# A change to a kernel

A Trainium2 kernel in raw Bass. Each change is traced through the code before it is run; then its result is given, and at the end why.

## The inputs

From the reference program:

~~~python
D_MODEL = 1024
BATCH = 1
SEQ = 256
DEPTH = 2
DEC_BATCH = 8
DEC_SEQ = 8
PAST_LEN = 256
PAGE_SIZE = 128
N_EVEN = (DEPTH + 1) // 2
N_ODD = DEPTH // 2
MOBA_HEADS = 8
MOBA_HEAD_DIM = 64
MOBA_BLOCK = 256
MOBA_TOPK = 3
QUERY_BLOCK = 128
ROPE_THETA = 10000.0
HG_HEADS = 4
HG_DK = 128
HG_DV = 128
HG_CHUNK = 64
LRU_WIDTH = D_MODEL
LRU_HEADS = 4
LRU_BLOCK = LRU_WIDTH // LRU_HEADS
CONV_WIDTH = 4
LRU_C = 8.0
N_GROUPS = 4
EXPERTS_PER_GROUP = 4
N_EXPERTS = N_GROUPS * EXPERTS_PER_GROUP
EXPERT_TOPK = 2
EXPERT_FF = D_MODEL // 2
NORM_EPS = 1e-6
MOBA_WIDTH = MOBA_HEADS * MOBA_HEAD_DIM
HG_KEY_WIDTH = HG_HEADS * HG_DK
HG_VAL_WIDTH = HG_HEADS * HG_DV
EVEN_SPLITS = (MOBA_WIDTH, 2 * MOBA_WIDTH, 3 * MOBA_WIDTH,
               3 * MOBA_WIDTH + HG_KEY_WIDTH,
               3 * MOBA_WIDTH + 2 * HG_KEY_WIDTH,
               3 * MOBA_WIDTH + 2 * HG_KEY_WIDTH + HG_VAL_WIDTH)
EVEN_IN_WIDTH = 3 * MOBA_WIDTH + 2 * HG_KEY_WIDTH + 2 * HG_VAL_WIDTH
~~~

The reference program's inputs, by name, type and shape:

~~~text
x_prompt: float32 [1, 256, 1024]
x_sample: float32 [8, 8, 1024]
c_prompt: float32 [1, 1024]
c_sample: float32 [8, 1024]
cache_k: float32 [1, 20, 128, 8, 64]
cache_v: float32 [1, 20, 128, 8, 64]
state_hgrn: float32 [1, 8, 4, 128, 128]
state_conv: float32 [1, 8, 3, 1024]
state_lru: float32 [1, 8, 1024]
page_table: int32 [8, 2]
ada_w: float32 [2, 1024, 6144]
ada_b: float32 [2, 6144]
norm_mix: float32 [2, 1024]
norm_ffn: float32 [2, 1024]
norm_final: float32 [1024]
w_in_even: float32 [1, 1024, 3584]
w_out_even: float32 [1, 1024, 1024]
hg_lower_bounds: float32 [2, 512]
hg_norm_w: float32 [1, 128]
w_in_odd: float32 [1, 1024, 2048]
conv_w: float32 [1, 4, 1024]
conv_b: float32 [1, 1024]
lru_wa: float32 [1, 4, 256, 256]
lru_ba: float32 [1, 1024]
lru_wx: float32 [1, 4, 256, 256]
lru_bx: float32 [1, 1024]
lru_lambda: float32 [1, 1024]
w_out_odd: float32 [1, 1024, 1024]
router_group_w: float32 [2, 1024, 4]
router_group_b: float32 [2, 4]
router_expert_w: float32 [2, 1024, 16]
router_expert_b: float32 [2, 16]
moe_w1: float32 [2, 16, 1024, 512]
moe_w3: float32 [2, 16, 1024, 512]
moe_w2: float32 [2, 16, 512, 1024]
~~~

## The kernel

This version passes the check below. Parts that the changes do not touch are left out, as marked.

~~~python
import itertools
from contextlib import ExitStack
import numpy as np
import concourse.bass as bass
from concourse import mybir
P = 128
D = 1024
DT = D // P
NP_TOK, NS_SEQ, S_LEN = 256, 8, 8
NS_TOK = NS_SEQ * S_LEN
T = NP_TOK + NS_TOK
NSEQ = 1 + NS_SEQ
TT = 3
TROWS = (128, 128, 64)
# ... lines 15 to 28 left out
EPS = 1e-6
# ... lines 30 to 44 left out
N_F, N_Q, N_I, N_G, N_QKV, N_TURN, N_MAIN = 0, 4, 8, 11, 15, 24, 30
# ... lines 46 to 79 left out
SLOT, ROUND = _slots()
def _places():
    main, ada = [], []
    for n, (first, _) in enumerate(_early()):
        (ada if first % 1 else main).append(AT_EVEN + n)
    return main, ada + [AT_EVEN + 7 + ADA_EARLY + i for i in range(BESIDE - ADA_EARLY)]
AT_MAIN, AT_BESIDE = _places()
assert len(SLOT) == N_PIECES
C_ADAB = 0
C_NMIX = C_ADAB + 96
C_NFFN = C_NMIX + 16
C_NFIN = C_NFFN + 16
C_LB = C_NFIN + 8
C_HGW = C_LB + 8
C_CONVW = C_HGW + 1
C_CONVB = C_CONVW + 32
C_BA = C_CONVB + 8
C_BX = C_BA + 8
C_LAM = C_BX + 8
N_COLS = C_LAM + 8
K_ID = 0
K_COS = K_ID + P
K_SIN = K_COS + TT * DH
K_MP = K_SIN + TT * DH
K_MS = K_MP + 384
K_M8 = K_MS + 256
# ... lines 106 to 113 stand in the diff
RW = 32
ALU = mybir.AluOpType
ACT = mybir.ActivationFunctionType
F32 = mybir.dt.float32
AX = mybir.AxisListType.X
class Chain:
    def __init__(self, eng, sem):
        self.eng, self.sem, self.n, self.it, self.per = eng, sem, 0, None, 0
    def enter(self, it, per):
        self.it, self.per, self.start = it, per, self.n
    def leave(self, trips):
        assert self.n - self.start == self.per, (self.n - self.start, self.per)
        self.n, self.it = self.start + self.per * trips, None
    def __call__(self, ins):
        ins.then_inc(self.sem, 1)
        self.n += 1
        self.eng.wait_ge(self.sem, self.n if self.it is None else self.it * self.per + self.n)
def build(nc, I, O):
    ctx = ExitStack()
    with ctx:
        sems = {}
        def sem(name):
            if name not in sems:
                sems[name] = ctx.enter_context(nc.semaphore(name))
            return sems[name]
        def sb(name, *shape, dt=F32):
            return ctx.enter_context(nc.sbuf_tensor(name, list(shape), dt))
        SCR = 23200
        scr = sb("scr", P, SCR)
        ring = [sb(f"ring{s}", P, PIECE) for s in range(RING)] + [scr[:, SCR - PIECE * i:SCR - PIECE * (i - 1)] for i in (2, 1)]
        wada = [r[:, :].rearrange("p (k c n) -> p k c n", k=2, c=4) for r in ring]
        w8 = [r[:, :].rearrange("p (k n) -> p k n", k=8) for r in ring]
        wab = [r[:, :].rearrange("p (e k n) -> p e k n", e=2, k=4) for r in ring]
        wab2 = [r[:, :].rearrange("p (e f n) -> p e f n", e=2, f=2) for r in ring]
        hT = sb("hT", P, DT, T)
        uT = sb("uT", P, DT, T)
        tmp = sb("tmp", P, DT, T)
# ... lines 151 to 156 stand in the diff
        stat = sb("stat", P, 64)
        rstd = sb("rstd", P, T)
        rw = sb("rw", P, 2, DT, RW)
        sb9 = sb("sb9", RW + NSEQ, 2, 20)
        sbt = sb("sbt", P, 2, TT, 20)
        rb = sb("rb", 1, 2, 20)
        over_i = sb("over_i", 1, 1, dt=mybir.dt.int32)
        most_i = sb("most_i", 1, 2, dt=mybir.dt.int32)
        pages = sb("pages", 1, 2 * NS_SEQ, dt=mybir.dt.int32)
        banks = ctx.enter_context(nc.psum_tensor("banks", [P, 8, 512], F32))
        ps = [banks[:, b, :] for b in range(8)]
        sadd = sb("sadd", P, 2, NS_TOK)
        def carve(at, *shape):
            n = int(np.prod(shape))
            assert at + n <= SCR, (at, n)
            v = scr[:, at:at + n]
            if len(shape) == 1:
                return v
            names = "abcd"[:len(shape)]
            return v.rearrange(f"p ({' '.join(names)}) -> p {' '.join(names)}",
                               **{c: s for c, s in zip(names, shape)})
        ident = const[:, K_ID:K_ID + P]
        q = carve(0, HG, T)
        f = carve(1280, HG, T)
        W = [carve(2560, HG, T), carve(3840, HG, T)]
        pre = carve(5120, HG, T)
# ... lines 183 to 215 left out
        rcol = stat[:, 48:51]
# ... lines 217 to 219 left out
        srow = carve(2560, D)
# ... lines 221 to 231 left out
        lsp = sb("lsp", P, 7, DT)
# ... lines 233 to 254 left out
        utok = carve(7424, TT, D)
# ... lines 256 to 261 left out
            return mods[:, l, 24 * w:24 * w + 8, :]
        def gate(s):
            l, w = s // 2, s % 2
            return mods[:, l, 24 * w + 16:24 * w + 24, :]
        def row_bank(g):
            return 2 if g in (1, 2, 3) else 6
        def turn_bank(g):
            return 3 if g in (1, 2, 3) else 7
        block = ctx.enter_context(nc.Block())
        @block.sync
        def _(sp):
            def load(n, src, dst=None):
                s, r = SLOT[n], ROUND[n]
                if r >= 1:
                    sp.wait_ge(sem(f"piece_used{s}"), r)
                sp.dma_start(ring[s][:, :] if dst is None else dst[s], src).then_inc(sem(f"piece_in{s}"), 16)
            halves = [r[:, :].rearrange("p (e n) -> p e n", e=2) for r in ring]
            def experts(l, apart):
                at = AT_MOE[l]
                for p in range(NPAIR):
                    for i in range(6):
                        if p == 0 and i == 2:
                            for name, n in apart:
                                sp.wait_ge(sem(name), n)
                        load(at + 6 * p + i, I["ew"][l, 2 * p:2 * p + 2, i, :, :].rearrange("e p n -> p e n"), halves)
                sp.wait_ge(sem("over_ready"), l + 1)
                most = sp.value_load(most_i[0:1, l:l + 1], min_val=0, max_val=NE - 1)
# ... lines 289 to 294 stand in the diff
            experts(0, (("res0_ps", 1), ("kv_stored", 64)))
            for n in range(AT_ODD, AT_MOE[1]):
                load(n, I["w"][n - MOE_PIECES, :, :])
            experts(1, (("odd_mix_ready", 2), ("ends_stored", 32)))
        @block.gpsimd
# ... lines 300 to 305 stand in the diff
            pool.wait_ge(sem("pages_in"), 16)
            for s in range(4):
                if s == 1:
                    pool.wait_ge(sem("supd_ps"), 2 * HG)
                if s == 2:
                    pool.wait_ge(sem("hgrn_stored"), 16 * HG)
                if s == 3:
                    pool.wait_ge(sem("turned_ev"), N_MAIN - N_TURN)
                    pool.wait_ge(sem("kv_stored"), 64)
                for b in (2 * s, 2 * s + 1):
                    for g in range(PAST_PAGES):
                        pg = pool.value_load(pages[0:1, 2 * b + g:2 * b + g + 1], min_val=0, max_val=N_PHYS - 1)
                        for dst, src in ((past_k[b][g], I["kT"]), (past_v[b][g], I["v"])):
                            pool.dma_start(dst, src[bass.ds(pg, 1), :, :].rearrange("o p n -> p (o n)"))\
                                .then_inc(sem(f"past_in{s}"), 16)
            pool.wait_ge(sem("kv_stored"), 64)
            pool.wait_ge(sem("h_ready"), 2 * DT)
            pool.dma_start(hist, I["convT"]).then_inc(sem("hist_in"), 16)
            pool.dma_start(lru0, I["lruT"]).then_inc(sem("hist_in"), 16)
            pool.wait_ge(sem("ends_ready"), 2)
            pool.dma_start(O["lruT"], ends).then_inc(sem("ends_stored"), 16)
            pool.dma_start(O["convT"], cst).then_inc(sem("ends_stored"), 16)
            pool.wait_ge(sem("hgrn_stored"), 16 * HG)
# ... lines 329 to 340 stand in the diff
                    elif n >= 1:
                        e.wait_ge(sem("h_ready"), DT * (n - 1) + m + 1)
                        if n == 1 and m == 0:
                            e.wait_ge(sem("hgrn_stored"), 16 * HG)
                    e.activation(sq[:, m, :], hT[:, m, :], ACT.Square).then_inc(sem("sq_ready"), 1)
# ... lines 346 to 354 stand in the diff
                    e.activation(rms, rstd[:, :], ACT.Exp, scale=0.5).then_inc(sem("rms_ready"), 1)
# ... lines 356 to 369 stand in the diff
                e.wait_ge(sem("lr_ev"), 5 * l + 5)
            def shift_prompt():
                e.wait_ge(sem("gain_ready"), 1)
                e.wait_ge(sem("h_scaled"), 1)
                for m in range(1, DT, 2):
                    e.activation(uT[:, m, 0:NP_TOK], tmp[:, m, 0:NP_TOK], ACT.Identity, scale=gain[:, 0, m, 0:1],
                                 bias=shift(0)[:, m, 0:1]).then_inc(sem("u_odd"), 1)
            def weights(l, n):
                dst, src = ((rt[:, :, 4:8], rt[:, :, 0:4]), (rt[:, :, 41:42], rt[:, :, 40:41]))[n]
                e.wait_ge(sem("rexp_in"), 2 * l + n + 1)
                e.activation(dst, src, ACT.Exp).then_inc(sem("rexp_out"), 1)
            def dense(l):
                def pair(p, it=None):
                    base = 8 * p if it is None else it * 16 + 8 * p
                    for k in range(8):
                        e.wait_ge(sem(f"h1_ps{l}"), base + k + 1)
                        if it is not None or 8 * p + k >= 2:
                            e.wait_ge(sem(f"h1_used{l}"), base + k - 1)
                        e.activation(sig[:, k % 2, :], ps[k % 2][:, 0:T], ACT.Sigmoid).then_inc(sem(f"sg_ready{l}"), 1)
                for p in range(2):
                    pair(p)
                with e.Fori(1, NPAIR // 2) as it:
                    for p in range(2):
                        pair(p, it)
            def routed(l):
                for q in range(JOBS):
# ... lines 396 to 411 left out
            def experts(l):
                for n in range(6):
                    t, d0 = n // 2, 512 * (n % 2)
                    if n == 4:
                        weights(l, 0)
                    e.wait_ge(sem("utok_ps"), 6 * l + n + 1)
                    e.activation(utok[0:TROWS[t], t, d0:d0 + 512], ps[n % 4][0:TROWS[t], :], ACT.Copy,
                                 scale=rcol[0:TROWS[t], t:t + 1]).then_inc(sem("utok_ev"), 1)
                weights(l, 1)
                gathered(l, 0)
                e.wait_ge(sem("over_ready"), l + 1)
                over = e.value_load(over_i[0:1, 0:1], min_val=0, max_val=T)
                with e.If(over > 0):
                    dense(l)
                with e.Else():
                    routed(l)
            def gelu(i):
                e.wait_ge(sem("gelu_in"), i + 1)
                e.activation(gt[:, 4 * i:4 * i + 4, :], gt[:, 4 * i:4 * i + 4, :], ACT.Tanh).then_inc(sem("gelu_out"), 1)
            def root(i):
                e.wait_ge(sem("om_ready"), i + 1)
                e.activation(t1[:, 4 * i:4 * i + 4, :], t1[:, 4 * i:4 * i + 4, :], ACT.Sqrt).then_inc(sem("root_ready"), 1)
            def ada_row(g):
                e.wait_ge(sem("ada_ps"), g + 1)
                if g >= 2:
                    e.wait_ge(sem("ada_turned"), g)
# ... lines 438 to 443 stand in the diff
            e.activation(stat[:, 8:12], stat[:, 12:16], ACT.Sigmoid).then_inc(sem("lb_ready"), 1)
            for h in range(HG):
                e.wait_ge(sem("main_ps"), N_F + h + 1)
                e.activation(f[:, h, :], ps[(N_F + h) % 2][:, 0:T], ACT.Sigmoid).then_inc(sem("f_ev"), 1)
            for n0, dst in ((N_Q, q), (N_G, g)):
                for h in range(HG):
                    if n0 == N_G and h == 2:
                        ada_row(1)
                    e.wait_ge(sem("main_ps"), n0 + h + 1)
                    e.activation(dst[:, h, :], ps[(n0 + h) % 2][:, 0:T], ACT.Sigmoid).then_inc(sem("gate_ready"), 1)
            ada_row(2)
            ada_row(3)
            for t, rows in enumerate(TROWS):
                e.wait_ge(sem("o_ps"), t + 1)
                e.activation(sqo[:, :, P * t:P * t + rows],
                             ps[4 + t][:, 0:HG * rows].rearrange("p (h n) -> p h n", h=HG), ACT.Square)\
                    .then_inc(sem("osq_ready"), 1)
            def store_tokens(name, n, src):
                e.wait_ge(sem("main_ev"), n + 3 - N_Q)
                e.dma_start(O[name][0:256, :].rearrange("(t p) n -> p t n", p=P), src[:, 0:2, :]).then_inc(sem("kv_stored"), 16)
                e.dma_start(O[name][256:T, :], src[0:64, 2, :]).then_inc(sem("kv_stored"), 16)
            store_tokens("k", N_QKV + 3, ktk)
            store_tokens("v", N_QKV + 6, vtok)
# ... lines 467 to 473 stand in the diff
                w, t = (n - N_TURN) // 3, n % 3
                rows = TROWS[t]
                e.wait_ge(sem("main_ps"), n + 1)
                e.copy(qkT[:, w, :, P * t:P * t + rows], ps[n % 2][:, :].rearrange("p (a n) -> p a n", a=4)[:, :, 0:rows])\
                    .then_inc(sem("turned_ev"), 1)
                if n >= N_MAIN - HG:
                    h = n - N_MAIN + HG
                    e.wait_ge(sem("supd_ev"), 2 * h + 2)
                    e.dma_start(O["hgrn"][:, :, h, :], S_END[:, :, h, :]).then_inc(sem("hgrn_stored"), 16)
            def spread_out(s):
                e.wait_ge(sem("spv_used"), s + 1)
                if s >= 1:
                    e.wait_ge(sem("spvT_ps"), s)
                e.copy(pvs, ps[4][:, :]).then_inc(sem("spv_row"), 1)
            def turned_weights(u):
                e.wait_ge(sem("pT_ps"), u + 1)
                if u >= HEADS + 2:
                    e.wait_ge(sem("spv_used"), u - HEADS - 1)
                elif u >= 2:
                    e.wait_ge(sem("ppv_ps"), u - 1)
                if u < HEADS:
                    e.copy(pT[:, u % 2, :], ps[2 + u % 2][:, 0:384]).then_inc(sem("pT_ready"), 1)
                else:
                    e.copy(pT[:, u % 2, 0:256], ps[2 + u % 2][:, 0:256])
                    e.copy(pT[0:64, u % 2, 256:384], ps[2 + u % 2][0:64, 256:384]).then_inc(sem("pT_ready"), 1)
            for u in range(UNITS):
# ... lines 500 to 502 left out
                for i, (lo, hi) in enumerate(((0, 128), (128, 384)) if u < HEADS else ((0, 320),)):
                    e.activation(sc[:, u % 2, lo:hi], sc[:, u % 2, lo:hi], ACT.Exp, bias=sm[:, u % 2, i:i + 1],
# ... lines 505 to 521 left out
            e.copy(srow[seqs, 512:D], ps[3][seqs, :]).then_inc(sem("bias_ev"), 1)
# ... lines 523 to 525 left out
            for h in range(4):
                for i in range(4):
                    dst, b, m = (rT, iT)[i // 2], (C_BA, C_BX)[i // 2], 2 * h + i % 2
                    e.wait_ge(sem("lru_ready"), 4 * h + i + 1)
                    e.activation(dst[:, m, :], ps[4 + i][:, 0:T], ACT.Sigmoid,
                                 bias=cols[:, b + m:b + m + 1]).then_inc(sem("lru_ev"), 1)
                if h % 2:
                    half = slice(2 * h - 2, 2 * h + 2)
                    e.wait_ge(sem("lru_ev"), 4 * h + 4)
                    for m in range(half.start, half.stop):
                        e.activation(aT[:, m, :], rT[:, m, :], ACT.Exp, scale=lsp[:, 5, m:m + 1])
                    for m in range(half.start, half.stop):
                        e.activation(t1[:, m, :], rT[:, m, :], ACT.Tanh, scale=lsp[:, 6, m:m + 1])\
# ... lines 539 to 555 left out
        def _(pe):
# ... lines 557 to 586 left out
            def project(at, src, name, n0=0, u_of=None, banks=(0, 1, 2, 3), l=None):
                piece(at)
                for m in range(4):
# ... lines 590 to 592 left out
                    last = group(ps[banks[n % 4]][:, 0:T],
                                 [(w8[SLOT[at]][:, k, P * m:P * m + P], src[:, k, :]) for k in range(DT)],
# ... lines 595 to 633 left out
            def ada_product(g, j):
# ... lines 635 to 638 left out
                for k in range(2):
                    for c in range(4):
                        ins = mm(ps[row_bank(g)][CW * c:CW * c + CW, :], cT[:, 2 * j + k, :], wada[SLOT[n]][:, k, c, :],
# ... lines 642 to 653 left out
            pe.wait_ge(sem("ones_ready"), 1)
            norm(0)
            pe.wait_ge(sem("cT_in"), 16)
            for j in range(4):
                ada_product(0, j)
            pe.wait_ge(sem("const_in"), 16)
# ... lines 660 to 751 left out
            def turn_tokens(n):
                src, t = (qtok, ktk)[(n - N_TURN) // 3], n % 3
                rows, bank = TROWS[t], main_bank(n)
                for p in range(PAIRS):
                    last = pe.transpose(bank[:, P * p:P * p + rows], src[0:rows, t, P * p:P * p + P], ident[0:rows, 0:rows])
# ... lines 757 to 805 left out
            pe.wait_ge(sem("oln_ready"), 1 + len(HEAD_3))
# ... lines 807 to 852 left out
                if s == 0:
                    pe.wait_ge(sem("ppv_ev"), PAIRS - 1)
                else:
                    pe.wait_ge(sem("spv_row"), s)
                for g in range(PAST_PAGES):
                    for e in range(2):
                        mm(ps[4][64 * e:64 * e + 64, :], pT[:, s % 2, P * g + 64 * e:P * g + 64 * e + 64],
                           past_v[2 * s + e][g], start=(g == 0), stop=False)
                for e in range(2):
                    last = mm(ps[4][64 * e:64 * e + 64, :], pT[0:NS_TOK, s % 2, 256 + 64 * e:320 + 64 * e],
                              vtok[0:NS_TOK, 2, :], start=False, stop=True)
                last.then_inc(sem("spv_used"), 1)
            def values(u):
                pe.wait_ge(sem("pT_ready"), u + 1)
                if u < HEADS:
                    prompt_values(u)
                else:
                    sample_values(u - HEADS)
            def turn_out(s):
                pe.wait_ge(sem("spv_row"), s + 1)
                if s == 0:
                    pe.wait_ge(sem("ppv_ev"), PAIRS)
                else:
                    pe.wait_ge(sem("spv_ev"), s)
                for p in range(PAIRS):
                    last = pe.transpose(ps[5][:, P * p:P * p + P], pvs[:, P * p:P * p + P], ident)
# ... lines 879 to 885 stand in the diff
                        mm(o, shift(2 * l + 1)[:, m, :], rw[:, l, m, 0:20], start=(m == 0), stop=False)
                    last = mm(o, ones[0:1, 0:NSEQ], rb[0:1, l, :], start=False, stop=True)
                last.then_inc(sem("bias_ps"), 1)
            def biases_out():
                pe.wait_ge(sem("bias_ev"), 1)
                mm(ps[7][:, 0:40], ones[RW:RW + 1, :], sb9[RW:RW + 1, :, :].rearrange("p l n -> p (l n)"), start=True, stop=True)
                mm(ps[7][0:NS_TOK, 64:104], const[seqs, K_OH:K_OH + NS_TOK], sb9[seqs, :, :].rearrange("p l n -> p (l n)"),
                   start=True, stop=True).then_inc(sem("bias_ps"), 1)
            def shift_rows(l, half, bank):
                for i in range(4):
                    last = mm(ps[bank][seqs, P * i:P * i + P], shift(2 * l + 1)[:, 4 * half + i, :], ident, start=True, stop=True)
                last.then_inc(sem("bias_ps"), 1)
            def out_first(m):
                if m == 0:
                    piece(AT_EVEN_OUT)
                    pe.wait_ge(sem("hgrn_done"), 1)
                    pe.wait_ge(sem("ada_ev"), 6)
                elif m == 1:
                    pe.wait_ge(sem("mask_done"), UNITS)
                elif m == 3:
                    pe.wait_ge(sem("pT_ready"), UNITS - 1)
                group(ps[OUT_BANK[m]][:, 0:T], [(w_out[:, k, P * m:P * m + P], mixT[:, k, :]) for k in range(4, DT)],
                      final=False)
            for n in range(UNITS + 3):
                if n < UNITS:
                    scores(n)
# ... lines 912 to 932 left out
            def lr_product(l, m):
# ... lines 934 to 937 left out
                mm(ps[5][0:RW, 0:T], rw[:, l, m, :], uT[:, m, :], start=(m == 0), stop=(m == DT - 1))
# ... lines 939 to 1026 left out
            def slots(l):
# ... lines 1028 to 1031 left out
                tri = const[:, K_TRI:K_TRI + P]
# ... lines 1033 to 1230 left out
        def _(v):
# ... lines 1232 to 1241 left out
            def norm(n):
# ... lines 1243 to 1246 left out
                elif n == 0:
                    v.wait_ge(sem("rstd_ready"), 1)
                    tt(tmp[:, :, :], hT[:, :, :], over(rstd[:, :], DT, 1), MUL).then_inc(sem("h_scaled"), 1)
                    v.wait_ge(sem("h_scaled"), 1)
                else:
                    v.wait_ge(sem("rstd_ready"), 3)
                    for c in range(4):
                        x = uT[:, 2 * c:2 * c + 2, :]
                        tt(x, x, over(rstd[:, :], 2, 1), MUL).then_inc(sem("y_ready"), 1)
# ... lines 1256 to 1271 left out
            def gained(n, m):
                v.wait_ge(sem("h_ready"), DT * (n - 1) + m + 1)
                if n in (1, 3):
                    ts(uT[:, m, 0:NP_TOK], hT[:, m, 0:NP_TOK], gain[:, n, m, 0:1], None, MUL)
                    tt(bt(uT[:, m, NP_TOK:T]), bt(hT[:, m, NP_TOK:T]), over(gain[:, n, m, 1:NSEQ], S_LEN), MUL)\
                        .then_inc(sem("g_ready"), 1)
                elif n == 4:
                    last = ts(uT[:, m, :], hT[:, m, :], cols[:, C_NFIN + m:C_NFIN + m + 1], None, MUL)
                    if m == DT - 1:
                        step(last)
                else:
                    ts(uT[:, m, 0:NP_TOK], hT[:, m, 0:NP_TOK], gain[:, n, m, 0:1], None, MUL)
            def gained_sample(n):
                tt(bt3(uT[:, :, NP_TOK:T]), bt3(hT[:, :, NP_TOK:T]), over(gain[:, n, :, 1:NSEQ], S_LEN, 3), MUL)
            def residual(n, name, banks=(0, 1, 2, 3)):
                for m in range(DT):
# ... lines 1288 to 1291 left out
                    src = ps[banks[m % 4]]
                    step(tt(bt(sadd[:, m % 2, :]), bt(src[:, NP_TOK:T]), over(gate(n)[:, m, 1:NSEQ], S_LEN), MUL))
                    stt(hT[:, m, 0:NP_TOK], src[:, 0:NP_TOK], gate(n)[:, m, 0:1], hT[:, m, 0:NP_TOK], MUL, ADD)\
                        .then_inc(sem(f"{name}_ev"), 1)
                    v.wait_ge(sem(f"{name}_ev"), m + 1)
                    tt(hT[:, m, NP_TOK:T], hT[:, m, NP_TOK:T], sadd[:, m % 2, :], ADD).then_inc(sem("h_ready"), 1)
                    gained(n + 1, m)
            def top1(src, m, eq, c, oh):
                step(v.tensor_reduce(rt[:, :, m:m + 1], src, AX, MAX))
                step(tt(rt[:, :, eq:eq + 4], src, rt[:, :, m:m + 1].broadcast_to([P, TT, 4]), GE))
                step(tt(rt[:, :, eq:eq + 4], rt[:, :, eq:eq + 4], over(const[:, K_RANK:K_RANK + 4], TT, 1), MUL))
                step(v.tensor_reduce(rt[:, :, c:c + 1], rt[:, :, eq:eq + 4], AX, MAX))
                step(tt(rt[:, :, oh:oh + 4], rt[:, :, eq:eq + 4], rt[:, :, c:c + 1].broadcast_to([P, TT, 4]), EQ))
            def router(l):
# ... lines 1306 to 1309 left out
                tt(srms[seqs, :], const[seqs, K_OH:K_OH + NS_TOK], rrow[seqs, NP_TOK:T], MUL).then_inc(sem("g_ready"), 1)
# ... lines 1311 to 1314 left out
                step(tt(lg, ps[4][:, 0:192].rearrange("p (t n) -> p t n", t=TT)[:, :, 0:20], over(rcol, 20), MUL))
# ... lines 1316 to 1341 left out
            def slots(l):
# ... lines 1343 to 1354 left out
                tt(fits[0:1, 32:32 + NE], fits[0:1, 16:16 + NE], const[0:1, K_IOTA:K_IOTA + NE], MUL)
# ... lines 1356 to 1374 left out
            iota = const[:, K_IOTA:K_IOTA + SLOTS].unsqueeze(1).unsqueeze(1).broadcast_to([P, TT, 2, SLOTS])
# ... lines 1376 to 1379 left out
            def routed(l):
# ... lines 1381 to 1389 left out
                def add_out(q):
                    for d in range(DT):
                        v.wait_ge(sem(f"out_ps{l}"), DT * q + d + 1)
                        src = ps[(7, 0, 1)[d % 3]][:, 0:T]
                        ins = cp(yacc[:, d, :], src) if q == 0 else tt(yacc[:, d, :], yacc[:, d, :], src, ADD)
# ... lines 1395 to 1426 left out
            def experts(l):
# ... lines 1428 to 1437 left out
                step(tt(hT[:, :, NP_TOK:T], hT[:, :, NP_TOK:T], yacc[:, :, NP_TOK:T], ADD))
                for m in range(DT):
                    stt(hT[:, m, 0:NP_TOK], yacc[:, m, 0:NP_TOK], gate(n)[:, m, 0:1], hT[:, m, 0:NP_TOK], MUL, ADD)\
# ... lines 1441 to 1444 left out
            def dense(l):
# ... lines 1446 to 1449 left out
                link(v.reciprocal(rstd[:, :], ps[7][:, 0:T]))
                tt(uT[:, :, :], uT[:, :, :], over(rstd[:, :], DT, 1), MUL)
# ... lines 1452 to 1460 left out
                            c = comb[0:rows, t, g:g + 1] if it is None else comb[0:rows, t, bass.ds(it * 4 + g, 1)]
                            last = ts(cdiag[0:rows, x, t, :], ident[0:rows, :], c, None, MUL)
                        last.then_inc(sem(f"spread_ready{l}"), 1)
                    for x in range(2):
                        v.wait_ge(sem(f"back_ps{l}"), k(2 * p + x + 1, 2))
                        cp(cb[:, x, :], ps[7][:, 0:T]).then_inc(sem(f"back_ev{l}"), 1)
                    for j in range(8):
                        f, x, g = j // 2, j % 2, 8 * p + j
                        v.wait_ge(sem(f"sg_ready{l}"), k(g + 1, 8))
                        tt(act[:, x, f, :], sig[:, j % 2, :], ps[j % 2][:, 0:T], MUL).then_inc(sem(f"h1_used{l}"), 1)
                    v.wait_ge(sem(f"back_ev{l}"), k(2 * p + 2, 2))
                    v.wait_ge(sem(f"h1_used{l}"), k(8 * p + 8, 8))
                    for j in range(8):
                        f, x, g = j // 2, j % 2, 8 * p + j
                        a = act[:, x, f, :]
                        v.wait_ge(sem(f"h3_ps{l}"), k(g + 1, 8))
                        tt(a, a, ps[2 + j % 2][:, 0:T], MUL).then_inc(sem(f"expert_step{l}"), 1)
                        v.wait_ge(sem(f"expert_step{l}"), k(g + 1, 8))
                        tt(a, a, cb[:, x, :], MUL).then_inc(sem(f"act_in{l}"), 1)
                    for m in range(DT):
                        v.wait_ge(sem(f"out_ps{l}"), k(DT * p + m + 1, DT))
                        tt(yacc[:, m, :], yacc[:, m, :], ps[4 + m % 3][:, 0:T], ADD).then_inc(sem(f"out_ev{l}"), 1)
                    v.wait_ge(sem(f"out_ev{l}"), k(DT * (p + 1), DT))
                for p in range(2):
                    pair(p)
                with v.Fori(1, NPAIR // 2) as it:
# ... lines 1487 to 1493 stand in the diff
            tt(stat[:, 12:16], cols[:, C_LB:C_LB + 4], cols[:, C_LB + 4:C_LB + 8], SUB).then_inc(sem("lb_in"), 1)
            def decay_rates():
                v.wait_ge(sem("lam_out"), 1)
                step(ts(L[3], L[1], 2.0, None, ADD))
                step(v.reciprocal(L[3], L[3]))
                step(tt(L[3], L[3], L[1], MUL))
                step(tt(L[4], L[3], L[3], MUL))
                step(ts(L[5], L[4], 1.0 / 17, 1.0 / 15, MUL, ADD))
                for k in range(13, 0, -2):
                    step(tt(L[5], L[5], L[4], MUL))
                    step(ts(L[5], L[5], 1.0 / k, None, ADD))
                step(tt(L[5], L[5], L[3], MUL))
                step(ts(L[2], L[2], 0.0, None, MAX))
                step(stt(L[5], L[5], 2.0, L[2], MUL, ADD))
                ts(L[6], L[5], 8.0, None, MUL)
                step(ts(L[5], L[5], -8.0, None, MUL))
            flat_mods = mods[:, :, :, :].rearrange("p l m b -> p (l m) b")
            def ada(g):
                v.wait_ge(sem("ada_turned"), g + 1)
                b = cols[:, C_ADAB + 16 * g:C_ADAB + 16 * g + 16].rearrange("p (c m) -> p c m", c=4)
                tt(flat_mods[:, 16 * g:16 * g + 16, :].rearrange("p (c m) b -> p c m b", c=4),
                   ps[turn_bank(g)][:, :].rearrange("p (m c b) -> p c m b", m=4, c=4)[:, :, :, 0:NSEQ],
                   over(b, NSEQ, 3), ADD).then_inc(sem("ada_ev"), 1)
            def gains(l, w):
                c = (C_NMIX, C_NFFN)[w] + 8 * l
                v.wait_ge(sem("ada_ev"), 3 * l + 1 + 2 * w)
                stt(gain[:, 2 * l + w, :, :], mods[:, l, 24 * w + 8:24 * w + 16, :], 1.0,
                    over(cols[:, c:c + 8], NSEQ), ADD, MUL).then_inc(sem("gain_ready"), 1)
# ... lines 1522 to 1529 left out
            step(ts(stat[:, 28:32], stat[:, 8:12], -1.0, 1.0, MUL, ADD))
            for h in range(HG):
                v.wait_ge(sem("f_ev"), h + 1)
                last = ts(f[:, h, :], f[:, h, :], stat[:, 28 + h:29 + h], stat[:, 8 + h:9 + h], MUL, ADD)
# ... lines 1534 to 1553 left out
            def gated(n, dst, w=None):
                h = n % 4 if n < N_I else n - N_G
                v.wait_ge(sem("gate_ready"), h + 1 if n < N_I else HG + h + 1)
                src = ps[n % 2][:, 0:T]
                if w is None:
                    tt(dst[:, h, :], dst[:, h, :], src, MUL).then_inc(sem("main_ev"), 1)
                else:
                    stt(dst[:, h, :], dst[:, h, :], w, src, MUL, MUL).then_inc(sem("main_ev"), 1)
            def last_tile():
                return [(slice(64 * x, 64 * x + 64), slice(256 * x, 256 * x + 256)) for x in range(2)]
            def straight(n, dst, t):
                v.wait_ge(sem("main_ps"), n + 1)
                if t < 2:
                    cp(dst[:, t, :], ps[n % 2]).then_inc(sem("main_ev"), 1)
                else:
                    for r, c in last_tile():
                        last = cp(dst[0:64, t, c], ps[n % 2][r, c])
                    last.then_inc(sem("main_ev"), 1)
            def rotary(n, dst, t):
                rows = TROWS[t]
                v.wait_ge(sem("main_ps"), n + 1)
                cos = const[0:rows, K_COS + DH * t:K_COS + DH * t + DH]
                sin = const[0:rows, K_SIN + DH * t:K_SIN + DH * t + DH]
# ... lines 1577 to 1583 left out
                tt(dst[0:rows, t, :], rt1[0:rows, :], rt2[0:rows, :], ADD).then_inc(sem("main_ev"), 1)
                v.wait_ge(sem("main_ev"), n + 1 - N_Q)
            def masked():
                for t, rows in enumerate(TROWS):
                    v.wait_ge(sem("intra_ps"), CH)
                    x = ps[4 + t][0:rows, 0:HG * rows].rearrange("p (h r c) -> p h c r", h=HG, r=CH)
                    m = const[0:rows, K_M8:K_M8 + rows].rearrange("p (c r) -> p c r", r=CH)
                    tt(AT[0:rows, t, :, 0:rows].rearrange("p h (c r) -> p h c r", r=CH), x, over(m, HG, 1), MUL)                        .then_inc(sem("at_ev"), 1)
            def level(i):
                v.wait_ge(sem("level_ps"), i + 1)
                m = const[:, K_ML + 64 * i:K_ML + 64 * i + 64]
# ... lines 1595 to 1621 left out
            def expand(h):
                if h >= 2:
                    v.wait_ge(sem("supd_ps"), 2 * h - 2)
                tt(vx[h % 2][0:NS_TOK, :, :], over(vt[0:NS_TOK, 2, P * h:P * h + P], NS_SEQ, 1),
                   over(const[0:NS_TOK, K_SQ:K_SQ + NS_SEQ], P, 2), MUL).then_inc(sem("vx_ready"), 1)
            def decay(h):
                S = S_END[:, 1:NSEQ, h, :]
                last = tt(S, S, over(tot[0][:, h, 32:40], P, 2), MUL)
                return last
            def sample_states(h):
                for i in range(2):
                    n = 2 * h + i
                    v.wait_ge(sem("supd_ps"), n + 1)
                    S = S_END[:, 1 + 4 * i:5 + 4 * i, h, :]
                    ins = tt(S, S, ps[(7, 3)[i]][:, :].rearrange("p (b n) -> p b n", b=4), ADD)
                    ins.then_inc(sem("supd_ev"), 1)
            def out_hgrn():
                v.wait_ge(sem("orstd_ready"), 1)
                tt(mixT[:, 4:8, :], g, sqo, MUL).then_inc(sem("hgrn_done"), 1)
            decay_rates()
            for h in range(HG):
                gated(N_Q + h, q)
            v.wait_ge(sem("main_ev"), HG)
            tt(pre, pre, q, MUL).then_inc(sem("qpre_ready"), 1)
            for t in range(TT):
                straight(N_I + t, vt, t)
                weigh(2 + t)
            for h in range(HG):
                gated(N_G + h, g, cols[:, C_HGW:C_HGW + 1])
                if h < 3:
                    weigh(5 + h)
                if h == 2:
                    ada(1)
# ... lines 1655 to 1660 stand in the diff
                    straight(n, dst, t)
                if i == 0:
                    masked()
                elif i <= LEVELS:
                    level(i - 1)
                    if i == 2:
                        ada(2)
                elif i == 5:
                    for j in range(TT):
                        turned_keys(j)
                elif i == 6:
                    states()
                    gated_out(0)
                elif i == 7:
                    v.wait_ge(sem("keys_ev"), TT)
                    gated_out(1)
                    gated_out(2)
                    for h in range(HG):
                        last = decay(h)
                    step(last)
                    expand(0)
                    expand(1)
                    ada(3)
                else:
                    for h in range(HG):
                        sample_states(h)
# ... lines 1687 to 1699 left out
            def prompt_front(h):
                s, x = sm[:, h % 2, :], sc[:, h % 2, :]
                v.wait_ge(sem("score_ps"), h + 1)
                stt(x, ps[h % 2][:, 0:384], SCALE, const[:, K_MP:K_MP + 384], MUL, ADD).then_inc(sem("mask_done"), 1)
# ... lines 1704 to 1713 left out
            def sample_front(s):
# ... lines 1715 to 1717 left out
                stt(x[:, 256:320], ps[s % 2][:, 256:320], SCALE, const[:, K_MS + 64 * s:K_MS + 64 * s + 64], MUL, ADD)\
# ... lines 1719 to 1767 left out
            def conv(m):
                xp, xs = xc[:, m, 0:NP_TOK], bt(xc[:, m, NP_TOK:T])
                for j in range(CONV):
                    w = cols[:, C_CONVW + 8 * j + m:C_CONVW + 8 * j + m + 1]
                    rp, rs = recP[:, m, j:j + NP_TOK], recS[:, m, :, j:j + S_LEN]
                    if j == 0:
                        b = cols[:, C_CONVB + m:C_CONVB + m + 1]
# ... lines 1775 to 1782 left out
            for n in range(8):
                v.wait_ge(sem("odd_ps"), n + 1)
                src = ps[n % 4]
                tt(recP[:, n, 3:3 + NP_TOK], src[:, 0:NP_TOK], rstd[:, 0:NP_TOK], MUL)
                tt(recS[:, n, :, 3:3 + S_LEN], bt(src[:, NP_TOK:T]), bt(rstd[:, NP_TOK:T]), MUL).then_inc(sem("odd_ev"), 1)
# ... lines 1788 to 1792 left out
            def branch(m):
                v.wait_ge(sem("odd_ps"), 9 + m)
                tt(gT[:, m, :], ps[m % 4][:, 0:T], rstd[:, :], MUL).then_inc(sem("odd_ev"), 1)
# ... lines 1796 to 1856 left out
def shape_constants():
    f = np.float32
    K = np.zeros((P, N_CONST), f)
    K[:, K_ID:K_ID + P] = np.eye(P, dtype=f)
    half = DH // 2
    inv = np.power(f(10000.0), -np.arange(half, dtype=f) / f(half)).astype(f)
    pos = np.concatenate([np.arange(NP_TOK), np.tile(PAST_PAGES * PAGE + np.arange(S_LEN), NS_SEQ)]).astype(f)
    ang = np.zeros((TT * P, half), f)
    ang[:T] = pos[:, None] * inv[None, :]
    cos, sin = np.cos(ang).astype(f), np.sin(ang).astype(f)
    for t in range(TT):
        r = slice(P * t, P * t + P)
        K[:, K_COS + DH * t:K_COS + DH * t + DH] = np.concatenate([cos[r], cos[r]], 1)
        K[:, K_SIN + DH * t:K_SIN + DH * t + DH] = np.concatenate([-sin[r], sin[r]], 1)
    row, col = np.arange(P)[:, None], np.arange(2 * P)[None, :]
    K[:, K_MP:K_MP + 128] = np.where(col[:, :P] <= row, 0, FAR)
    K[:, K_MP + 128:K_MP + 384] = np.where(col <= row + P, 0, FAR)
    e, q = np.arange(P) // 64, np.arange(P) % 8
    for s in range(4):
        key = np.arange(64)[None, :]
        ok = (key // 8 == (2 * s + e)[:, None]) & (key % 8 <= q[:, None])
        K[:, K_MS + 64 * s:K_MS + 64 * s + 64] = np.where(ok, 0, FAR)
    tok = np.arange(P)
    K[:, K_M8:K_M8 + P] = (tok[:, None] // CH == tok // CH) & (tok[:, None] <= tok)
    for i in range(LEVELS):
        n = CH << i
        right = tok[tok // n % 2 == 1]
# ... lines 1884 to 1890 stand in the diff
        K[RW + 1 + b, K_OH + S_LEN * b:K_OH + S_LEN * b + S_LEN] = 1
    return K
def kernel(**a):
    import concourse.bacc as bacc
    from concourse.bass_utils import run_bass_kernel_spmd
    a = {k: np.asarray(x) for k, x in a.items()}
    def feat(x):
        return np.ascontiguousarray(x.reshape(x.shape[0], -1, P).transpose(2, 1, 0))
    def columns(x):
        return x.reshape(-1, P).T
    def pieces(w, n):
        k = w.shape[0] // P
        return w.reshape(k, P, -1, n).transpose(2, 1, 0, 3).reshape(-1, P, k * n)
    even = pieces(a["w_in_even"][0], 512)
    def thirds(l):
        up = [a[n][l].reshape(NE, 2, 4, P, FF).transpose(0, 1, 3, 2, 4).reshape(NE, 2, P, PIECE // 2)
              for n in ("moe_w1", "moe_w3")]
        down = a["moe_w2"][l].reshape(NE, 2, 2, P, D).transpose(0, 1, 3, 2, 4).reshape(NE, 2, P, PIECE // 2)
        return np.concatenate([*up, down], 1)
    lru = np.stack([a["lru_wa"][0], a["lru_wx"][0]]).reshape(2, 4, 2, P, 256).transpose(3, 0, 1, 2, 4).reshape(1, P, PIECE)
    odd = pieces(a["w_in_odd"][0], 512)
    def quarters(w):
        return w.reshape(4, 2, P, 3, 4, 512).transpose(3, 0, 2, 1, 4, 5).reshape(-1, P, PIECE)
    ada = np.concatenate([quarters(a["ada_w"][0]), quarters(a["ada_w"][1])])
    early = np.empty((7 + BESIDE, *even.shape[1:]), np.float32)
    early[np.array(AT_MAIN) - AT_EVEN] = even[[4, 3, 5, 6, 0, 1, 2]]
# ... lines 1917 to 1919 left out
    x = np.concatenate([a["x_prompt"].reshape(-1, D), a["x_sample"].reshape(-1, D)])
    c = np.concatenate([a["c_prompt"], a["c_sample"]])
    cols = np.concatenate([columns(a[n]) for n in ("ada_b", "norm_mix", "norm_ffn", "norm_final", "hg_lower_bounds",
                                                   "hg_norm_w", "conv_w", "conv_b", "lru_ba", "lru_bx", "lru_lambda")], 1)
    rw = np.concatenate([a["router_group_w"], a["router_expert_w"]], 2).reshape(2, DT, P, 20).transpose(2, 0, 1, 3)
    rw = np.concatenate([rw, np.zeros((P, 2, DT, RW - 20), np.float32)], 3)
    rb = np.concatenate([a["router_group_b"], a["router_expert_b"]], 1)[None]
    n_phys = a["cache_k"].shape[1]
    kT = a["cache_k"][0].reshape(n_phys, PAGE, PAIRS, P).transpose(0, 3, 2, 1).reshape(n_phys, P, 512)
    arrays = {
        "w": w, "ew": np.stack([thirds(0), thirds(1)]), "xT": feat(x), "cT": np.concatenate([feat(c), np.zeros((P, DT, CW - NSEQ), np.float32)], 2), "cols": cols, "const": shape_constants(), "rw": rw, "rb": rb,
# ... lines 1931 to 1938 left out
    I = {k[3:]: nc.dram_tensor(k, x.shape, mybir.dt.from_np(x.dtype), kind="ExternalInput").ap() for k, x in arrays.items()}
    O = {k: nc.dram_tensor(f"out_{k}", s, F32, kind="ExternalOutput").ap() for k, s in _OUTS.items()}
    build(nc, I, O)
    r = run_bass_kernel_spmd(nc, [arrays], core_ids=[0]).results[0]
    y = r["out_yT"].transpose(2, 1, 0).reshape(T, D)
    kv = [r[f"out_{n}"] for n in "kv"]
    hg = r["out_hgrn"].transpose(1, 2, 0, 3)[None]
    conv = r["out_convT"].transpose(2, 3, 1, 0).reshape(1, NSEQ, 3, D)
    lru = r["out_lruT"].transpose(2, 1, 0).reshape(1, NSEQ, D)
    C = np.ascontiguousarray
    return (C(y[:NP_TOK].reshape(1, NP_TOK, D)), C(y[NP_TOK:].reshape(NS_SEQ, S_LEN, D)),
# ... lines 1950 to 1952 left out
~~~

## The check

Each version is built for the chip and then run in the instruction-level simulator with its race detector on. The run must end, and the outputs must be finite and agree with the reference within bounds. A version can fail by a data race, a semaphore race, a deadlock, NaN or inf, wrong values, a read of memory that it has not written, or a refusal by the build. The simulator fills memory that was never written with NaN and refuses most reads of bytes that still belong to an earlier tile.

## Change 1, to the kernel above

~~~diff
--- before.py
+++ after.py
@@ -106,8 +106,7 @@
 K_ML = K_M8 + P
 K_SQ = K_ML + 256
 K_RANK = K_SQ + NS_SEQ
-K_EPS = K_RANK + 4
-K_TRI = K_EPS + 1
+K_TRI = K_RANK + 4
 K_IOTA = K_TRI + P
 K_OH = K_IOTA + P
 N_CONST = K_OH + 64
@@ -151,6 +150,7 @@
         const = sb("const", P, N_CONST)
         cols = sb("cols", P, N_COLS)
         ones = sb("ones", P, P)
+        eps = sb("eps", P, 1)
         cT = sb("cT", P, DT, CW)
         mods = sb("mods", P, 2, 48, NSEQ)
         gain = sb("gain", P, 4, DT, NSEQ)
@@ -289,6 +289,7 @@
                 for i in range(3):
                     load(at + 6 * NPAIR + i, I["ew"][l, bass.ds(most, 1), 2 * i:2 * i + 2, :, :]
                          .rearrange("o h p n -> p (o h) n"), halves)
+            sp.dma_start(hT[:, :, :], I["xT"]).then_inc(sem("xT_in"), 16)
             for n in range(AT_MOE[0]):
                 load(n, I["w"][n, :, :])
             sp.wait_ge(sem("past_in3"), 128)
@@ -300,6 +301,7 @@
         def _(pool):
             pool.dma_start(pages[:, :], I["pages"]).then_inc(sem("pages_in"), 16)
             pool.memset(ones[:, :], 1.0).then_inc(sem("ones_ready"), 1)
+            pool.memset(eps[:, :], EPS).then_inc(sem("ones_ready"), 1)
             pool.wait_ge(sem("keys_ps"), TT)
             pool.dma_start(S_END[:, 1:NSEQ, :, :], I["s0"]).then_inc(sem("s0_in"), 16)
             pool.wait_ge(sem("hgrn_done"), 1)
@@ -329,12 +331,16 @@
             pool.wait_ge(sem("ends_stored"), 32)
         @block.scalar
         def _(e):
-            for name, dst in (("cT", cT[:, :, :]), ("xT", hT[:, :, :]), ("const", const[:, :]), ("cols", cols[:, :]),
-                              ("rw", rw[:, :, :, :]), ("rb", rb[:, :, :])):
-                e.dma_start(dst, I[name]).then_inc(sem("router_in" if name in ("rw", "rb") else f"{name}_in"), 16)
+            e.dma_start(cT[:, :, :], I["cT"]).then_inc(sem("cT_in"), 16)
+            e.dma_start(const[:, 0:K_COS], I["const"][:, 0:K_COS]).then_inc(sem("const_in"), 16)
+            e.dma_start(cols[:, :], I["cols"]).then_inc(sem("cols_in"), 16)
+            def later_inputs():
+                e.dma_start(const[:, K_COS:N_CONST], I["const"][:, K_COS:N_CONST]).then_inc(sem("router_in"), 16)
+                e.dma_start(rw[:, :, :, :], I["rw"]).then_inc(sem("router_in"), 16)
+                e.dma_start(rb[:, :, :], I["rb"]).then_inc(sem("router_in"), 16)
             def squares(n):
                 if n >= 1:
-                    e.activation(stat[:, 56:57], const[:, K_EPS:K_EPS + 1], ACT.Ln)
+                    e.activation(stat[:, 56:57], eps[:, :], ACT.Ln)
                 for m in range(DT):
                     if n == 0 and m == 0:
                         e.wait_ge(sem("xT_in"), 16)
@@ -346,9 +352,9 @@
             def norm(n):
                 squares(n)
                 if n == 0:
-                    e.wait_ge(sem("const_in"), 16)
+                    e.wait_ge(sem("ones_ready"), 2)
                 e.wait_ge(sem("sumsq_ready"), n // 2 + 1)
-                e.activation(rstd[:, :], ps[7][:, 0:T], ACT.Ln, bias=const[:, K_EPS:K_EPS + 1], scale=1.0 / D)\
+                e.activation(rstd[:, :], ps[7][:, 0:T], ACT.Ln, bias=eps[:, :], scale=1.0 / D)\
                     .then_inc(sem("rms_ready"), 1)
                 e.wait_ge(sem("rms_ready"), (1, 2, 4)[n // 2])
                 if n == 2:
@@ -356,14 +362,13 @@
                 e.activation(rstd[:, :], rstd[:, :], ACT.Exp, scale=-0.5).then_inc(sem("rstd_ready"), 1)
             def norm_ffn(l):
                 squares(2 * l + 1)
-                eps = const[:, K_EPS:K_EPS + 1]
                 e.wait_ge(sem("lr_ps"), 2 * l + 1)
                 e.copy(lr[0:64, 0:T], ps[5][0:64, 0:T]).then_inc(sem("lr_ev"), 1)
                 e.activation(rrow[32:64, :], ps[5][32:64, 0:T], ACT.Ln, bias=eps[32:64, :], scale=1.0 / D).then_inc(sem("lr_ev"), 1)
                 e.wait_ge(sem("lr_ev"), 5 * l + 2)
                 e.activation(rrow[32:64, :], rrow[32:64, :], ACT.Exp, scale=0.5).then_inc(sem("lr_ev"), 1)
                 e.wait_ge(sem("lr_ps"), 2 * l + 2)
-                e.activation(rcol, ps[4][:, 0:192].rearrange("p (t n) -> p t n", t=TT)[:, :, 32], ACT.Ln, bias=eps, scale=1.0 / D)\
+                e.activation(rcol, ps[4][:, 0:192].rearrange("p (t n) -> p t n", t=TT)[:, :, 32], ACT.Ln, bias=eps[:, :], scale=1.0 / D)\
                     .then_inc(sem("lr_ev"), 1)
                 e.wait_ge(sem("lr_ev"), 5 * l + 4)
                 e.activation(rcol, rcol, ACT.Exp, scale=-0.5).then_inc(sem("lr_ev"), 1)
@@ -438,6 +443,7 @@
                 e.copy(mrow(g), ps[row_bank(g)][:, :]).then_inc(sem("ada_row"), 1)
             norm(0)
             ada_row(0)
+            later_inputs()
             shift_prompt()
             e.wait_ge(sem("lb_in"), 1)
             e.activation(lsp[:, 1, :], lsp[:, 0, :], ACT.Exp, scale=-1.0).then_inc(sem("lam_out"), 1)
@@ -467,7 +473,7 @@
             e.wait_ge(sem("osum_ps"), 1)
             sums = [(sqo[:, 0:3, :], banks[:, 4:7, 0:T])] + [(sqo[:, 3, lo:hi], ps[b][:, T:T + hi - lo]) for b, lo, hi in HEAD_3]
             for dst, src in sums:
-                e.activation(dst, src, ACT.Ln, bias=const[:, K_EPS:K_EPS + 1], scale=1.0 / P).then_inc(sem("oln_ready"), 1)
+                e.activation(dst, src, ACT.Ln, bias=eps[:, :], scale=1.0 / P).then_inc(sem("oln_ready"), 1)
             e.wait_ge(sem("oln_ready"), len(sums))
             e.activation(sqo, sqo, ACT.Exp, scale=-0.5).then_inc(sem("orstd_ready"), 1)
             for n in range(N_TURN, N_MAIN):
@@ -879,7 +885,7 @@
                 last.then_inc(sem("spvT_ps"), 1)
             w_out = w8[SLOT[AT_EVEN_OUT]]
             def biases():
-                pe.wait_ge(sem("router_in"), 32)
+                pe.wait_ge(sem("router_in"), 48)
                 for l in range(2):
                     o = ps[7][seqs, 20 * l:20 * l + 20]
                     for m in range(DT):
@@ -1487,7 +1493,6 @@
                     for p in range(2):
                         pair(p, it)
             v.wait_ge(sem("cols_in"), 16)
-            v.wait_ge(sem("const_in"), 16)
             L = [lsp[:, i, :] for i in range(7)]
             step(ts(L[2], cols[:, C_LAM:C_LAM + DT], -1.0, None, MUL))
             tt(L[0], L[2], cols[:, C_LAM:C_LAM + DT], MAX)
@@ -1655,6 +1660,8 @@
             v.wait_ge(sem("qpre_ready"), 1)
             for i in range(9):
                 n, dst, t = N_QKV + i, (qtok, ktk, vtok)[i // 3], i % 3
+                if i == 0:
+                    v.wait_ge(sem("router_in"), 48)
                 if i < 6:
                     rotary(n, dst, t)
                 else:
@@ -1884,7 +1891,6 @@
         K[:, K_ML + 64 * i:K_ML + 64 * i + 64] = (tok[:, None] // (2 * n) == right // (2 * n)) & (tok[:, None] // n % 2 == 0)
     K[:, K_SQ:K_SQ + NS_SEQ] = tok[:, None] // S_LEN == np.arange(NS_SEQ)
     K[:, K_RANK:K_RANK + 4] = [4, 3, 2, 1]
-    K[:, K_EPS] = EPS
     K[:, K_TRI:K_TRI + P] = row < np.arange(P)[None, :]
     K[:, K_IOTA:K_IOTA + P] = np.arange(P)
     for b in range(NS_SEQ):
~~~

### Trace

1. Hunks in order.
 - K_EPS goes; K_TRI, K_IOTA, K_OH and N_CONST each drop by one column.
 - New SBUF `eps` [128,1].
 - SP now issues the hT load (`xT_in`) ahead of the weight loads.
 - Pool gets a second memset, into `eps`, with another `ones_ready` increment.
 - Scalar: the input loop becomes cT, `const[:, 0:K_COS]` (`const_in`) and cols, plus `later_inputs` with the rest of const, rw and rb, 16 each on `router_in`; the Ln warm-up reads `eps`.
 - Scalar `norm`: `const_in` wait becomes `ones_ready` 2; bias is `eps`.
 - `norm_ffn`: local eps removed, bias slices of the new tensor.
 - `later_inputs()` called after `ada_row(0)`.
 - HGRN Ln bias becomes `eps`.
 - PE `biases` waits `router_in` 48, not 32.
 - Vector drops its `const_in` wait at the start and gains `router_in` 48 at i == 0 of the QKV loop.
 - `shape_constants` drops the K_EPS fill.

2. Column arithmetic. With DH = 64 (MOBA_HEAD_DIM): K_COS = 128, K_SIN = 320, K_MP = 512, K_MS = 896, K_M8 = 1152, K_ML = 1280, K_SQ = 1536, K_RANK = 1544. K_TRI is now 1548, K_IOTA 1676, K_OH 1804, N_CONST 1868. The rank fill covers 1544 to 1547, so it does not touch K_TRI. The host array is built with the same names and N_CONST, so DRAM and SBUF widths agree. The two DMAs cover 0:128 and 128:1868, disjoint and complete.

3. Space. `eps` adds one fp32 per partition and `const` loses one. RING is among the left-out lines, so no total can be formed; the growth is negligible.

4. Does `eps` hold its value before its first reader? The writer is `pool.memset(eps[:, :], EPS).then_inc(sem("ones_ready"), 1)`, the second increment. The first scalar reader is the Ln in `norm(0)`. `squares(0)` skips the warm-up because of `if n >= 1`, and then `e.wait_ge(sem("ones_ready"), 2)` stands before the Ln. Every later use (`squares(1)` on, `norm_ffn`, the HGRN Ln) is on the same engine after that wait. All 128 partitions are written, so `eps[32:64, :]` is covered too.

5. Does `ones_ready` now let PE through early? PE has `pe.wait_ge(sem("ones_ready"), 1)`, and the total is 2. Could the eps increment arrive first? Both memsets are Pool instructions. The Trainium skill's GPSIMD page says a core starts instruction N+1 only when it has finished its share of N, and that an instruction completes when all eight cores are done. So the second completion cannot precede the first. Value 1 therefore always means `ones` is written, and value 2 means both are.

6. Operand legality of the new biases. `eps[:, :]` is a [128,1] fp32 SBUF operand, the pointer form ACTIVATE takes. For `rrow[32:64, :]` the bias is `eps[32:64, :]`, matching the input partitions of `ps[5][32:64, 0:T]`. For `rcol` and the HGRN sums all are 128 partitions. A Pool memset into SBUF is an ordinary operation.

7. The hT load. SP issues `sp.dma_start(hT[:, :, :], I["xT"]).then_inc(sem("xT_in"), 16)` with no wait; nothing earlier touches hT. Scalar's first read is guarded by `e.wait_ge(sem("xT_in"), 16)` at n == 0, m == 0. Vector's first printed read, `tt(tmp[:, :, :], hT[:, :, :], ...)`, waits `rstd_ready` 1, which scalar raises after its squares. That chain covers it. The weight pieces go to `ring[s]`, other bytes and other semaphores.

8. `const_in` after the split. It now means only the identity. PE keeps `pe.wait_ge(sem("const_in"), 16)` after the four `ada_product(0, j)` calls, and `ident` is `const[:, 0:128]`, exactly the first DMA. The transposes in `turn_tokens` and `turn_out`, and the matmuls in `shift_rows`, follow on PE.

9. Vector without `const_in`. Its identity read is in `dense`, `ts(cdiag[0:rows, x, t, :], ident[0:rows, :], c, None, MUL)`. By then Vector has waited on many PE semaphores raised after PE's `const_in` wait, `main_ps` in `rotary` among them, so the load is ordered transitively. The start-up code that stood behind the wait (`L[2]`, `L[0]`, `stat[:, 12:16]`) reads cols and lsp, and `cols_in` remains.

10. Vector reads of columns 128 and up. The printed ones are `rotary` (K_COS, K_SIN), `masked` (K_M8), `level` (K_ML), `expand` (K_SQ), `prompt_front` (K_MP), `sample_front` (K_MS), `top1` (K_RANK), the router (K_OH) and slots (K_IOTA). In the loop, i = 0 does `v.wait_ge(sem("router_in"), 48)`, then `rotary`, then `masked()`; i = 1 does `level(0)`; i = 7 does `expand(0)` and `expand(1)`, the first K_SQ reads. Before the loop run `decay_rates`, `gated`, `straight`, `weigh` and `ada(1)`. `gated`, `straight`, `ada` and `decay_rates` read no const. The body of `weigh` is left out, so nothing is claimed about it.

11. `router_in` counting. Three DMAs give 16 each, total 48, and both printed waits ask 48, so no partial mix of increments can satisfy them. Had `biases` stayed at 32, it would have asked for less than the total of 48; the hunk changes it. PE reads of rw and rb in `biases` follow that wait, as does K_OH in `biases_out`. The K_TRI matmul and `lr_product` belong to the later MoE stage, behind it in PE order.

12. Can the moved issue deadlock? `later_inputs()` follows `ada_row(0)`, which waits `ada_ps` 1. PE raises that from `ada_product(0, ...)`, needing `cT_in` and ring pieces; the first loads on SP need no `piece_used`. `norm(0)` needs `xT_in`, `ones_ready` 2 and PE's square sums. None of that needs `router_in`. Vector blocks on 48 only at QKV, well after scalar has issued the DMAs, which carry no waits of their own. No cycle results.

13. Do leftover names break the build? No printed line after the change names K_EPS. The local `eps` of `norm_ffn` is removed and its uses resolve to the tensor in `build`; `bias=eps` there became `eps[:, :]`. `later_inputs` is defined in the scalar body before its call.

14. Weighing. No printed line fails. The riskiest new access is Vector's read of `const[0:rows, K_COS + ...]` with the load deferred; `v.wait_ge(sem("router_in"), 48)` at i == 0 closes it. The remaining doubt is an early const read in left-out Vector or PE lines. The forecast is a pass.

Verdict before the run: it passes the check (chance of passing: 88 in 100).

### Result

The version passed the check.

## Why change 1 passed

A near version failed with a semaphore race:

~~~text
SemaphoreRace: PE (I-1547) waits for semaphore $134 const_in >= 16, which can be met by Activation (I-647) (incremented it to 16) and also by Activation (I-665) (incremented it to 32): on hardware the wait may pass after either.
~~~

From that version to this one:

~~~diff
--- before.py
+++ after.py
@@ -336,5 +336,5 @@
             e.dma_start(cols[:, :], I["cols"]).then_inc(sem("cols_in"), 16)
             def later_inputs():
-                e.dma_start(const[:, K_COS:N_CONST], I["const"][:, K_COS:N_CONST]).then_inc(sem("const_in"), 16)
+                e.dma_start(const[:, K_COS:N_CONST], I["const"][:, K_COS:N_CONST]).then_inc(sem("router_in"), 16)
                 e.dma_start(rw[:, :, :, :], I["rw"]).then_inc(sem("router_in"), 16)
                 e.dma_start(rb[:, :, :], I["rb"]).then_inc(sem("router_in"), 16)
@@ -886,5 +886,5 @@
             w_out = w8[SLOT[AT_EVEN_OUT]]
             def biases():
-                pe.wait_ge(sem("router_in"), 32)
+                pe.wait_ge(sem("router_in"), 48)
                 for l in range(2):
                     o = ps[7][seqs, 20 * l:20 * l + 20]
@@ -1662,5 +1662,5 @@
                 n, dst, t = N_QKV + i, (qtok, ktk, vtok)[i // 3], i % 3
                 if i == 0:
-                    v.wait_ge(sem("const_in"), 32)
+                    v.wait_ge(sem("router_in"), 48)
                 if i < 6:
                     rotary(n, dst, t)
~~~

It could most easily have broken at the split `const` load. PE waits `pe.wait_ge(sem("const_in"), 16)`, half of what two transfers on that semaphore would deliver.

In the near version the deferred `const[:, K_COS:N_CONST]` load also incremented `const_in`. The message says the PE wait can be met by I-647 (to 16) or by I-665 (to 32), most likely the identity load and the deferred load. `later_inputs()` follows `ada_row(0)`, and no printed line holds it until PE has passed its wait. Both loads leave the Activation queue, but the Trainium skill's DMA page says completion is not FIFO per issuing engine, and that increments of two DMAs in flight on one semaphore can fill a wait before the earlier data has landed. The message and the page agree. PE reading `ident` too early on a chip is not run.

Here the deferred load goes to `router_in`. `const_in` then has one 16-increment transfer, so 16 means the identity is present. `router_in` has three, 3 × 16 = 48, and both printed waits ask the full 48. The deciding rule, from that page and the message: a wait short of a shared semaphore's total does not say which transfer landed, unless each increment it does not count is ordered after the wait or after the increments it counts.

The trace in hindsight. The forecast was right. Steps 8 and 11 decided it: `const_in` "now means only the identity", and "Three DMAs give 16 each, total 48". Step 8 does not spell out the hazard of two loads on `const_in`, the one the near run showed; step 14 ranks Vector's deferred read first instead.

The column recount agrees: 128 up to 1868, taking DH as 64, whose definition is left out.

Steps 9, 11 and 12 rest partly on left-out lines: where `main_ps` and `ada_ps` are incremented, where `biases()` is called, and the SLOT and ROUND tables. Step 10 leaves `weigh` open; the pass settles in the simulator that no early `const` read there goes unordered.

To carry over. When one load is split into an early and a deferred DMA, check every wait on each semaphore they use: a wait below the total of all DMAs that may be in flight on it proves no particular one landed, even when one engine issues them all, unless each increment it does not count is ordered after the wait or after the increments it counts.
